# Decode-token rows taken from a full 128-token transpose, with the value broadcast and the SGU sample path moved to the upper partitions

A Trainium2 kernel in Tile, reviewed for correctness before it was run.

## The reference

~~~python
import jax, jax.numpy as jnp
from jax import lax
import numpy as np
D_MODEL = 2048
BATCH = 1
SEQ = 256
DEPTH = 2
DEC_BATCH = 8
DEC_SEQ = 1
PAST_LEN = 2048
PAGE_SIZE = 128
MIX_WIDTH = D_MODEL
N_MIXERS = 4
GROUP_WIDTH = MIX_WIDTH // N_MIXERS
POOL_WINDOWS = (2, 4, 8, 16)
POOL_GROUPS = len(POOL_WINDOWS)
POOL_CH = GROUP_WIDTH // POOL_GROUPS
POOL_BUF = max(POOL_WINDOWS) - 1
CONV_WIDTH = 3
RET_HEADS = 4
RET_HEAD_DIM = GROUP_WIDTH // RET_HEADS
RET_CHUNK = 128
ROPE_BASE = 10000.0
SGU_HEADS = 4
SGU_CH = GROUP_WIDTH // SGU_HEADS
SGU_CHUNK = 128
D_FF = ((8 * D_MODEL + 3 * 256 - 1) // (3 * 256)) * 256
IN_WIDTH = 10 * GROUP_WIDTH
NORM_EPS = 1e-6
kernel_name = 'hybrid_pool_conv_retention_sgu_step'
def rmsnorm(x, g):
    xf = x.astype(jnp.float32)
    y = xf * lax.rsqrt(jnp.mean(xf * xf, axis=-1, keepdims=True) + NORM_EPS)
    return (y * g.astype(jnp.float32)).astype(x.dtype)
def layernorm_f32(x):
    xf = x.astype(jnp.float32)
    mu = jnp.mean(xf, axis=-1, keepdims=True)
    xc = xf - mu
    return xc * lax.rsqrt(jnp.mean(xc * xc, axis=-1, keepdims=True) + NORM_EPS)
def pool_mixer(a, prev, start, w, scale):
    B, L, _ = a.shape
    ext = jnp.concatenate([prev.astype(a.dtype), a], axis=1).astype(jnp.float32)
    cs = jnp.pad(jnp.cumsum(ext, axis=1), ((0, 0), (1, 0), (0, 0)))
    end = cs[:, POOL_BUF + 1:]
    pos = start + jnp.arange(L)
    af = a.astype(jnp.float32)
    outs = []
    for gi, win in enumerate(POOL_WINDOWS):
        sl = slice(gi * POOL_CH, (gi + 1) * POOL_CH)
        lo = POOL_BUF + 1 - win
        wsum = end[..., sl] - cs[:, lo:lo + L, sl]
        cnt = jnp.minimum(pos + 1, win).astype(jnp.float32)[None, :, None]
        d = (wsum / cnt - af[..., sl]).astype(a.dtype)
        outs.append(jnp.einsum('blc,ce->ble', d, w[gi]))
    y = jnp.concatenate(outs, axis=-1) * scale
    return y, ext[:, -POOL_BUF:].astype(a.dtype)
def conv_mixer(bg, cg, hh, prev, w):
    z = cg * hh
    L = z.shape[1]
    ext = jnp.concatenate([prev.astype(z.dtype), z], axis=1)
    acc = ext[:, 0:L] * w[0]
    for kk in range(1, CONV_WIDTH):
        acc = acc + ext[:, kk:kk + L] * w[kk]
    return bg * acc, ext[:, -(CONV_WIDTH - 1):]
def rotary(x, pos):
    half = x.shape[-1] // 2
    inv = ROPE_BASE ** (-jnp.arange(half, dtype=jnp.float32) / half)
    ang = pos.astype(jnp.float32)[:, None] * inv[None, :]
    cos = jnp.cos(ang)[None, :, None, :]
    sin = jnp.sin(ang)[None, :, None, :]
    x1, x2 = x[..., :half], x[..., half:]
    return jnp.concatenate([x1 * cos - x2 * sin, x2 * cos + x1 * sin], axis=-1)
def retention(q, k, v, S0, start):
    B, L, _ = q.shape
    H, d = RET_HEADS, RET_HEAD_DIM
    pos = start + jnp.arange(L)
    f = lambda t: t.astype(jnp.float32).reshape(B, L, H, d)
    q = rotary(f(q), pos)
    k = rotary(f(k), pos) * (d ** -0.5)
    v = f(v)
    c = RET_CHUNK if L % RET_CHUNK == 0 else L
    n = L // c
    chunks = lambda t: t.reshape(B, n, c, H, d).transpose(1, 0, 3, 2, 4)
    lg = jnp.log1p(-(2.0 ** (-5.0 - jnp.arange(H, dtype=jnp.float32))))
    idx = jnp.arange(c, dtype=jnp.float32)
    diff = idx[:, None] - idx[None, :]
    decay_mask = jnp.where(diff >= 0, jnp.exp(jnp.maximum(diff, 0.0)[None] * lg[:, None, None]), 0.0)
    q_decay = jnp.exp((idx + 1.0)[None, :] * lg[:, None])[:, :, None]
    k_decay = jnp.exp((c - 1.0 - idx)[None, :] * lg[:, None])[:, :, None]
    chunk_decay = jnp.exp(c * lg)[:, None, None]
    def step(S, qkv):
        qc, kc, vc = qkv
        scores = jnp.einsum('bhid,bhjd->bhij', qc, kc) * decay_mask
        o = jnp.einsum('bhij,bhje->bhie', scores, vc) + jnp.einsum('bhid,bhde->bhie', qc * q_decay, S)
        S = chunk_decay * S + jnp.einsum('bhjd,bhje->bhde', kc * k_decay, vc)
        return S, o
    S, o = lax.scan(step, S0.astype(jnp.float32), (chunks(q), chunks(k), chunks(v)))
    o = o.transpose(1, 0, 3, 2, 4).reshape(B, L, H, d)
    return o, S
def sgu_mixer(u, v, w_s, b_s, norm_g):
    B, L, _ = u.shape
    vn = layernorm_f32(v) * norm_g.astype(jnp.float32)
    c = L if L <= SGU_CHUNK else SGU_CHUNK
    Lp = -(-L // c) * c
    vp = jnp.pad(vn, ((0, 0), (0, Lp - L), (0, 0))).reshape(B, Lp // c, c, SGU_HEADS, SGU_CH)
    tri = jnp.tril(jnp.ones((c, c), dtype=bool))
    w = jnp.where(tri[None], w_s[:, :c, :c].astype(jnp.float32), 0.0)
    bias = b_s[:, :c].astype(jnp.float32).T[None, None, :, :, None]
    mixed = jnp.einsum('hts,bnshe->bnthe', w, vp) + bias
    mixed = mixed.reshape(B, Lp, GROUP_WIDTH)[:, :L]
    y = (u.astype(jnp.float32) * mixed).astype(u.dtype)
    n_open = (L - 1) % SGU_CHUNK + 1
    return y, vn[:, L - n_open:].astype(u.dtype)
def decoder_layer(h, start, pool_prev, conv_prev, ret_prev,
                  norm1_g, w_in, pool_w, pool_scale, conv_w, ret_norm_g,
                  sgu_norm_g, sgu_w, sgu_b, w_out, norm2_g, w_gate_up, w_down):
    B, L, _ = h.shape
    xn = rmsnorm(h, norm1_g)
    p = jnp.einsum('bld,de->ble', xn, w_in)
    a, bg, cg, hh, q, k, v, g, u, vv = jnp.split(p, 10, axis=-1)
    y_a, pool_new = pool_mixer(a, pool_prev, start, pool_w, pool_scale)
    y_b, conv_new = conv_mixer(bg, cg, hh, conv_prev, conv_w)
    o, ret_new = retention(q, k, v, ret_prev, start)
    on = layernorm_f32(o).reshape(B, L, GROUP_WIDTH) * ret_norm_g.astype(jnp.float32)
    y_c = (jax.nn.silu(g.astype(jnp.float32)) * on).astype(h.dtype)
    y_d, sgu_rows = sgu_mixer(u, vv, sgu_w, sgu_b, sgu_norm_g)
    mix = jnp.concatenate([y_a, y_b, y_c, y_d], axis=-1)
    h = h + jnp.einsum('blm,md->bld', mix, w_out)
    hn = rmsnorm(h, norm2_g)
    gt, up = jnp.split(jnp.einsum('bld,df->blf', hn, w_gate_up), 2, axis=-1)
    h = h + jnp.einsum('blf,fd->bld', jax.nn.silu(gt) * up, w_down)
    return h, pool_new, conv_new, ret_new, sgu_rows
def setup_inputs(seed: int = 0) -> dict:
    key = jax.random.key(seed)
    ks = jax.random.split(key, 20)
    f32 = jnp.float32
    nrm = lambda k, shape, s: jax.random.normal(k, shape, f32) * s
    return {
        'x_prompt': nrm(ks[0], (BATCH, SEQ, D_MODEL), 1.0),
        'x_sample': nrm(ks[1], (DEC_BATCH, DEC_SEQ, D_MODEL), 1.0),
        'state_pool': nrm(ks[2], (DEPTH, DEC_BATCH, POOL_BUF, GROUP_WIDTH), 1.0),
        'state_conv': nrm(ks[3], (DEPTH, DEC_BATCH, CONV_WIDTH - 1, GROUP_WIDTH), 1.0),
        'state_ret': nrm(ks[4], (DEPTH, DEC_BATCH, RET_HEADS, RET_HEAD_DIM, RET_HEAD_DIM), 0.5),
        'norm1_g': 1.0 + nrm(ks[5], (DEPTH, D_MODEL), 0.02),
        'w_in': nrm(ks[6], (DEPTH, D_MODEL, IN_WIDTH), D_MODEL ** -0.5),
        'pool_w': nrm(ks[7], (DEPTH, POOL_GROUPS, POOL_CH, POOL_CH), POOL_CH ** -0.5),
        'pool_scale': 1.0 + nrm(ks[8], (DEPTH, GROUP_WIDTH), 0.02),
        'conv_w': nrm(ks[9], (DEPTH, CONV_WIDTH, GROUP_WIDTH), CONV_WIDTH ** -0.5),
        'ret_norm_g': 1.0 + nrm(ks[10], (DEPTH, GROUP_WIDTH), 0.02),
        'sgu_norm_g': 1.0 + nrm(ks[11], (DEPTH, GROUP_WIDTH), 0.02),
        'sgu_w': nrm(ks[12], (DEPTH, SGU_HEADS, SGU_CHUNK, SGU_CHUNK), SGU_CHUNK ** -0.5),
        'sgu_b': 1.0 + nrm(ks[13], (DEPTH, SGU_HEADS, SGU_CHUNK), 0.02),
        'w_out': nrm(ks[14], (DEPTH, MIX_WIDTH, D_MODEL), MIX_WIDTH ** -0.5),
        'norm2_g': 1.0 + nrm(ks[15], (DEPTH, D_MODEL), 0.02),
        'w_gate_up': nrm(ks[16], (DEPTH, D_MODEL, 2 * D_FF), D_MODEL ** -0.5),
        'w_down': nrm(ks[17], (DEPTH, D_FF, D_MODEL), D_FF ** -0.5),
        'final_norm_g': 1.0 + nrm(ks[18], (D_MODEL,), 0.02),
    }
def reference(x_prompt, x_sample, state_pool, state_conv, state_ret,
              norm1_g, w_in, pool_w, pool_scale, conv_w, ret_norm_g,
              sgu_norm_g, sgu_w, sgu_b, w_out, norm2_g, w_gate_up, w_down, final_norm_g):
    hp, hs = x_prompt, x_sample
    Bp = x_prompt.shape[0]
    pool_p, pool_s, conv_p, conv_s, ret_p, ret_s, sgu_p, sgu_s = [], [], [], [], [], [], [], []
    for l in range(DEPTH):
        lp = (norm1_g[l], w_in[l], pool_w[l], pool_scale[l], conv_w[l], ret_norm_g[l],
              sgu_norm_g[l], sgu_w[l], sgu_b[l], w_out[l], norm2_g[l], w_gate_up[l], w_down[l])
        hp, a1, b1, c1, d1 = decoder_layer(
            hp, 0,
            jnp.zeros((Bp, POOL_BUF, GROUP_WIDTH), x_prompt.dtype),
            jnp.zeros((Bp, CONV_WIDTH - 1, GROUP_WIDTH), x_prompt.dtype),
            jnp.zeros((Bp, RET_HEADS, RET_HEAD_DIM, RET_HEAD_DIM), jnp.float32),
            *lp)
        hs, a2, b2, c2, d2 = decoder_layer(hs, PAST_LEN, state_pool[l], state_conv[l], state_ret[l], *lp)
        pool_p.append(a1); conv_p.append(b1); ret_p.append(c1); sgu_p.append(d1)
        pool_s.append(a2); conv_s.append(b2); ret_s.append(c2); sgu_s.append(d2)
    y_prompt = rmsnorm(hp, final_norm_g)
    y_sample = rmsnorm(hs, final_norm_g)
    return (y_prompt, y_sample,
            jnp.stack(pool_p), jnp.stack(pool_s),
            jnp.stack(conv_p), jnp.stack(conv_s),
            jnp.stack(ret_p), jnp.stack(ret_s),
            jnp.stack(sgu_p), jnp.stack(sgu_s))
_drawn_inputs = setup_inputs
def setup_inputs(seed=0):
    import zlib
    import numpy as np
    out = dict(_drawn_inputs(seed))
    spreads = {}
    factors = {'pool_scale': 16.86,
     'ret_norm_g': 24.189,
     'sgu_norm_g': 7.699,
     'sgu_b': 4.404,
     'norm2_g': 3.452,
     'final_norm_g': 8.088}
    for name, (base, spread) in spreads.items():
        noise = np.random.default_rng([zlib.crc32(name.encode()), seed]).standard_normal(out[name].shape)
        drawn = base * np.exp(spread * noise) if base else spread * noise
        out[name] = __import__('jax').numpy.asarray(drawn.astype(out[name].dtype))
    for name, factor in factors.items():
        out[name] = (out[name] * factor).astype(out[name].dtype)
    return out
~~~

## The kernel before

This version passed the check below.

~~~python
from collections import deque
from contextlib import ExitStack
import numpy as np
import concourse.bass as bass
import concourse.tile as tile
from concourse import mybir
from concourse._compat import with_exitstack
F32 = mybir.dt.float32
F32R = mybir.dt.float32r
I32 = mybir.dt.int32
AF = mybir.ActivationFunctionType
ALU = mybir.AluOpType
AX = mybir.AxisListType
P = 128
L = 2
D = 2048
KD = D // P
NP = 256
NS = 8
T = NP + NS
PAST = 2048
GW = 512
NF = 44
NIN = 40
FGROUPS = ((0, 16), (16, 16), (32, 12))
EPS = 1e-6
WINDOWS = (2, 4, 8, 16)
RET_ROOT = 128.0 ** -0.5
SUB = 8
NH = 4
NR = 7
NT = 20
NRR = 33
TW = 272
TB = 88
VL = 32
LG = np.log1p(-(np.float32(2.0) ** (np.float32(-5.0) - np.arange(4, dtype=np.float32)))).astype(np.float32)
GAMMA = [float(v) for v in np.exp(LG)]
CHUNK_DECAY = [float(v) for v in np.exp(np.float32(128.0) * LG)]
C_G1, C_G2, C_PS, C_CW, C_RG, C_W0, NC_COL = 0, 16, 32, 36, 48, 52, 56
O_A, O_BG, O_CG, O_HH, O_Q, O_K, O_V, O_G, O_U, O_VV = range(0, NIN, 4)
@with_exitstack
def hybrid_step(ctx, tc, I, O):
    nc = tc.nc
    pe, ve, se, po, sy = nc.tensor, nc.vector, nc.scalar, nc.gpsimd, nc.sync
    sb = ctx.enter_context(tc.tile_pool(name="sb", bufs=1))
    pp = ctx.enter_context(tc.tile_pool(name="pp", bufs=1, space=bass.MemoryType.PSUM))
    def mk(name, shape, dt=F32):
        return sb.tile(shape, dt, tag=name, name=name)
    H4 = [mk(f"h{i}", [P, 4, T]) for i in range(4)]
    h = [H4[k // 4][:, k % 4, :] for k in range(KD)]
    XH = [mk(f"xh{k}", [P, T], F32R) for k in range(KD)]
    XL = [mk(f"xl{k}", [P, T], F32R) for k in range(KD)]
    raw = [mk(f"raw{i}", [P, SUB, P]) for i in range(NR)]
    whi = [mk(f"whi{i}", [P, SUB, P], F32R) for i in range(NH)]
    wlo = [mk(f"wlo{i}", [P, SUB, P], F32R) for i in range(NH)]
    rfree = deque(mk(f"r{i}", [P, T], F32R) for i in range(NRR))
    tfree = deque(mk(f"t{i}", [P, TW]) for i in range(NT))
    acc = [pp.tile([P, 512], F32, tag=f"acc{i}", name=f"acc{i}") for i in range(4)]
    misc = deque(pp.tile([P, 512], F32, tag=f"ms{i}", name=f"ms{i}") for i in range(4))
    tabs = mk("tabs", [P, 4, T])
    maskt = mk("maskt", [P, 4, P])
    qdec = mk("qdec", [P, 4, P])
    sq128 = mk("sq128", [P, 2, P])
    ident, cent = (sq128[:, i, :] for i in range(2))
    ccol = mk("ccol", [P, 6 + 4 * 16 + KD])
    kdec, rcnt = ccol[:, 0:4], ccol[:, 6:70].rearrange("p (g t) -> p g t", g=4)
    mean128, mean2048, gfin = ccol[:, 4:5], ccol[:, 5:6], ccol[:, 70:70 + KD]
    sel = mk("sel", [VL + NS, NS, P], F32R)
    cols = mk("cols", [P, NC_COL])
    sgrow = mk("sgrow", [P, GW])
    sbrow = mk("sbrow", [P, 4, P])
    sguw = mk("sguw", [P, 4, P])
    poolw = mk("poolw", [P, 4, P])
    exts = mk("exts", [P, 4, NS, 16])
    zs = mk("zs", [P, 4, NS, 3])
    pouts = mk("pouts", [P, 4, 15])
    couts = mk("couts", [P, 4, 2])
    ks = mk("ks", [P, 4, NS])
    qs = mk("qs", [P, 4, NS])
    vhl = mk("vhl", [VL + NS, GW], F32R)
    vhi, vlo = vhl[0:NS, :], vhl[VL:VL + NS, :]
    sst = [mk(f"sst{i}", [P, 4, P]) for i in range(3)]
    vn = [mk(f"vn{i}", [P, GW]) for i in range(2)]
    vns = mk("vns", [NS, GW])
    i8w = mk("i8w", [NS, 4, NS])
    stat = mk("stat", [P, 12])
    small = mk("small", [P, 3, 12])
    def ta():
        return tfree.popleft()
    def tf(*ts):
        tfree.extend(ts)
    def ma():
        return misc.popleft()
    def mf(*ts):
        misc.extend(ts)
    def mm(out, lhsT, rhs, start=True, stop=True):
        pe.matmul(out, lhsT, rhs, start=start, stop=stop)
    def tt(out, a, b, op, eng=None):
        (eng or ve).tensor_tensor(out=out, in0=a, in1=b, op=op)
    def stt(out, a, s, b, op0, op1):
        ve.scalar_tensor_tensor(out=out, in0=a, scalar=s, in1=b, op0=op0, op1=op1)
    def ts(out, a, s1, s2, op0, op1, eng=None):
        if s2 is None:
            (eng or ve).tensor_scalar(out=out, in0=a, scalar1=s1, scalar2=None, op0=op0)
        else:
            (eng or ve).tensor_scalar(out=out, in0=a, scalar1=s1, scalar2=s2, op0=op0, op1=op1)
    def scaled(out, a, s):
        se.activation(out, a, AF.Identity, scale=s)
    def f(ap):
        return ap.bitcast(F32)
    def rsqrt(out, m, t):
        ts(t.bitcast(I32), m.bitcast(I32), 1, None, ALU.logical_shift_right, None)
        ts(out.bitcast(I32), t.bitcast(I32), -1.0, float(0x5F3759DF), ALU.mult, ALU.add)
        for _ in range(3):
            stt(t, out, -0.5, out, ALU.mult, ALU.mult)
            tt(t, t, m, ALU.mult)
            stt(out, t, 1.5, out, ALU.add, ALU.mult)
    def split(src):
        hi, lo = rfree.popleft(), rfree.popleft()
        se.copy(hi[:], src)
        tt(lo[:], src, f(hi[:]), ALU.subtract)
        return hi, lo
    def split_ps(src, s):
        hi, lo = rfree.popleft(), rfree.popleft()
        scaled(hi[:], src, s)
        stt(lo[:], src, s, f(hi[:]), ALU.mult, ALU.subtract)
        return hi, lo
    def token_rsqrt(srcs, wcol):
        n = len(srcs)
        ps = ma()
        for c in range(3):
            cc = slice(c * TB, (c + 1) * TB)
            for i, parts in enumerate(srcs):
                for x, part in enumerate(parts):
                    mm(ps[:TB, c * n + i:c * n + i + 1], part[:, cc], wcol, x == 0, x == len(parts) - 1)
        w = 3 * n
        m, t, r = (small[:TB, q, :w] for q in range(3))
        ts(m, ps[:TB, :w], EPS, None, ALU.add, None)
        mf(ps)
        rsqrt(r, m, t)
        return r
    def token_bcast(ps, r, i, n):
        for c in range(3):
            mm(ps[:, c * TB:(c + 1) * TB], r[:, c * n + i:c * n + i + 1].to_broadcast([TB, P]), ident[:TB, :TB])
    class Rms:
        def __init__(self, second=KD - 1):
            self.parts = []
            self.second = second
            self.n = 0
        def add(self, src, eng=None):
            s = ta()
            if eng:
                tt(s[:, :T], src, src, ALU.mult, eng)
            else:
                se.activation(s[:, :T], src, AF.Square)
            if self.n in (0, self.second):
                self.parts.append(s)
            else:
                a = self.parts[-1]
                tt(a[:, :T], a[:, :T], s[:, :T], ALU.add, po if self.n < self.second else ve)
                tf(s)
            self.n += 1
        def stats(self):
            assert self.n == KD
            self.r = token_rsqrt([[p[:, :T] for p in self.parts]], mean2048)
            tf(*self.parts)
        def bcast(self, both=False):
            ps = ma()
            token_bcast(ps, self.r, 0, 1)
            r = ta()
            se.copy(r[:, :T], ps[:, :T])
            mf(ps)
            return (r, ps) if both else r
    def to_x(k, gcol):
        scaled(XH[k][:], h[k], gcol)
        stt(XL[k][:], h[k], gcol, f(XH[k][:]), ALU.mult, ALU.subtract)
    subs = []
    phases = []
    def cut(c, k0):
        n = min(SUB, c["nk"] - k0)
        c["subs"].append(len(subs))
        subs.append(dict(src=c["src"][:, k0:k0 + n, :], n=n, left=n))
    def chunk(src, nk, whole=True, **kw):
        c = dict(kw, nk=nk, src=src, subs=[], ps=None, left=nk)
        if whole:
            for k0 in range(0, nk, SUB):
                cut(c, k0)
        return c
    in_order = []
    for j in range(4):
        in_order += [O_V + j, O_K + j, O_Q + j]
    in_order += [O_VV + j for j in range(4)] + [O_U + j for j in range(4)]
    in_order += [O_G + j for j in range(4)] + [O_A + j for j in range(4)]
    for j in range(4):
        in_order += [O_CG + j, O_HH + j, O_BG + j]
    for l in range(L):
        cs = [chunk(I["w_in"][l, n], KD, l > 0, n=n) for n in in_order[:4]]
        if l == 0:
            for k0 in range(0, KD, SUB):
                for c in cs:
                    cut(c, k0)
        cs += [chunk(I["w_in"][l, n], KD, n=n) for n in in_order[4:]]
        phases.append(("in", l, 0, cs))
        phases.append(("out", l, 0, [chunk(I["w_out"][l, n], KD, n=n) for n in range(KD)]))
        for g, (f0, nf) in enumerate(FGROUPS):
            cs = []
            for ff in range(f0, f0 + nf):
                cs.append(chunk(I["w_gu"][l, ff], KD, f=ff, up=False))
                cs.append(chunk(I["w_gu"][l, NF + ff], KD, f=ff, up=True))
            phases.append(("gu", l, g, cs))
            phases.append(("dn", l, g, [chunk(I["w_dn"][l, n][:, f0:f0 + nf, :], nf, n=n) for n in range(KD)]))
    state = dict(load=0, split=0)
    def do_load(upto):
        while state["load"] < min(upto, len(subs)):
            j = state["load"]
            s = subs[j]
            sy.dma_start(out=raw[j % NR][:, :s["n"], :], in_=s["src"])
            state["load"] += 1
    def do_split(upto):
        while state["split"] < min(upto, len(subs)):
            j = state["split"]
            if j >= NH and subs[j - NH]["left"]:
                return
            do_load(j + 1)
            n = subs[j]["n"]
            src, hi, lo = raw[j % NR][:, :n, :], whi[j % NH][:, :n, :], wlo[j % NH][:, :n, :]
            se.copy(hi, src)
            tt(lo, src, f(hi), ALU.subtract)
            state["split"] += 1
            do_load(j + 1 + NR)
    accfree = deque(acc)
    tasks = []
    def step():
        for g in list(tasks):
            if next(g, "end") == "end":
                tasks.remove(g)
    def work(c, k0, k1, xs):
        if c["ps"] is None:
            c["ps"] = accfree.popleft()
        ps = c["ps"][:, :T]
        for k in range(k0, k1):
            j = c["subs"][k // SUB]
            if k == k0 or k % SUB == 0:
                do_split(j + NH)
                assert state["split"] > j
            wh, wl = whi[j % NH][:, k % SUB, :], wlo[j % NH][:, k % SUB, :]
            xh, xl = xs[k]
            mm(ps, wl, xh[:], c["left"] == c["nk"], False)
            mm(ps, wh, xl[:], False, False)
            c["left"] -= 1
            subs[j]["left"] -= 1
            mm(ps, wh, xh[:], False, c["left"] == 0)
    def run(cs, xs, evac, stats=None, bcast=None, hooks=None, defer=2):
        nk = cs[0]["nk"]
        if hooks:
            lead = len(hooks)
            for c, hook in zip(cs, hooks):
                work(c, 0, SUB, xs)
                hook()
            for i in range(lead):
                work(cs[i], SUB, nk, xs)
                if i == lead - 3:
                    stats()
                if i == lead - 2:
                    bcast()
        else:
            lead = 2
            a, b = cs[0], cs[1]
            work(a, 0, nk - 4, xs)
            if stats:
                stats()
            work(a, nk - 4, nk - defer, xs)
            work(b, 0, nk - 4, xs)
            if bcast:
                bcast()
            work(b, nk - 4, nk - defer, xs)
            work(a, nk - defer, nk, xs)
            work(b, nk - defer, nk, xs)
        late = None
        for i, c in enumerate(cs):
            if i == 1 and lead == 2:
                late = c
                continue
            if c["left"]:
                work(c, 0, nk, xs)
            for d in (late, c) if late else (c,):
                evac(d)
                accfree.append(d["ps"])
            late = None
            if i >= lead - 1:
                step()
    def layer_loads(l):
        if l == 0:
            sy.dma_start(out=maskt[:], in_=I["maskt"])
            sy.dma_start(out=qdec[:], in_=I["qdec"])
            po.dma_start(out=sel[:], in_=I["sel"].bitcast(F32R))
            se.mul(vhl[:], sq128[0:VL + NS, 0:1, 0:1].squeeze(2).to_broadcast([VL + NS, GW]), 0.0)
        if l > 0:
            sy.dma_start(out=cols[:], in_=I["cols"][l])
        sy.dma_start(out=exts[:], in_=I["s_pool"][l])
        sy.dma_start(out=zs[:], in_=I["s_conv"][l])
        sy.dma_start(out=sgrow[:], in_=I["sgrow"][l])
        sy.dma_start(out=sbrow[:], in_=I["sbrow"][l])
        sy.dma_start(out=sguw[:], in_=I["sgu_w"][l])
        sy.dma_start(out=poolw[:], in_=I["pool_w"][l])
        po.affine_select(out=sguw[:], in_=sguw[:], pattern=[[0, 4], [1, P]], compare_op=ALU.is_ge, fill=0.0,
                         base=0, channel_multiplier=-1)
        for b in range(3):
            sy.dma_start(out=sst[b][:], in_=I["s_ret"][l, :, b])
    mix = [None] * KD
    def in_phase(l, cs, rms, hooks=None):
        X = {}
        def bcast():
            r = X["r"] = rms.bcast()
            X["rt"] = []
            rt = X["rt"] = [ta() for _ in range(4)]
            for i in (2, 3, 0, 1):
                tt(rt[i][:, :T], tabs[:, i, :], r[:, :T], ALU.mult, po)
            if l == 0:
                layer_loads(0)
        kT, vT, qT, gs, ur, vvT, oT = {}, {}, {}, {}, {}, {}, {}
        def rotary(ps, out, cos, sin, sample):
            t2 = ta()
            tt(out[:, :T], ps[:, :T], cos[:, :T], ALU.mult)
            tt(t2[0:64, :T], ps[64:128, :T], sin[64:128, :T], ALU.mult)
            tt(t2[64:128, :T], ps[0:64, :T], sin[0:64, :T], ALU.mult)
            tt(out[:, :T], out[:, :T], t2[:, :T], ALU.add, po)
            po.tensor_copy(sample, out[:, NP:T])
            tf(t2)
        def evac(c):
            n = c["n"]
            ps, r = c["ps"], X["r"]
            grp, j = n // 4 * 4, n % 4
            if grp == O_K:
                kT[j] = ta()
                rotary(ps, kT[j], X["rt"][2], X["rt"][3], ks[:, j, :])
            elif grp == O_Q:
                qT[j] = ta()
                rotary(ps, qT[j], X["rt"][0], X["rt"][1], qs[:, j, :])
                if j == 3:
                    tf(*X["rt"])
                tasks.append(ret_prompt(j))
            elif grp == O_V:
                vT[j] = ta()
                tt(vT[j][:, :T], ps[:, :T], r[:, :T], ALU.mult)
            elif grp == O_VV:
                vvT[j] = ta()
                tt(vvT[j][:, :T], ps[:, :T], r[:, :T], ALU.mult)
                if j == 0:
                    tasks.append(ret_sample())
            elif grp == O_U:
                ur[j] = ta()
                tt(ur[j][:, :T], ps[:, :T], r[:, :T], ALU.mult)
                if j == 3:
                    tasks.append(sgu())
            elif grp == O_G:
                t, s = ta(), ta()
                tt(t[:, :T], ps[:, :T], r[:, :T], ALU.mult)
                se.activation(s[:, :T], t[:, :T], AF.Sigmoid)
                tt(s[:, :T], s[:, :T], t[:, :T], ALU.mult, po)
                tf(t)
                gs[j] = s
                if j == 3:
                    tasks.append(ret_norm())
            elif grp == O_A:
                e = ta()
                po.memset(e[:, 0:16], 0.0)
                tt(e[:, 16:16 + NP], ps[:, :NP], r[:, :NP], ALU.mult)
                tt(exts[:, j, :, 15], ps[:, NP:T], r[:, NP:T], ALU.mult)
                tasks.append(pool(j, e))
            elif grp == O_CG:
                t = X["cg"] = ta()
                tt(t[:, :T], ps[:, :T], r[:, :T], ALU.mult)
                tt(t[:, :T], t[:, :T], r[:, :T], ALU.mult, po)
            elif grp == O_HH:
                t, z = X["cg"], ta()
                po.memset(z[:, 0:2], 0.0)
                tt(z[:, 2:2 + NP], ps[:, :NP], t[:, :NP], ALU.mult)
                tt(zs[:, j, :, 2], ps[:, NP:T], t[:, NP:T], ALU.mult)
                y = X["ya"] = ta()
                cw = [cols[:, C_CW + 3 * j + i:C_CW + 3 * j + i + 1] for i in range(3)]
                ts(y[:, :NP], z[:, 0:NP], cw[0], None, ALU.mult, None)
                stt(y[:, :NP], z[:, 1:1 + NP], cw[1], y[:, :NP], ALU.mult, ALU.add)
                stt(y[:, :NP], z[:, 2:2 + NP], cw[2], y[:, :NP], ALU.mult, ALU.add)
                ts(y[:, NP:T], zs[:, j, :, 0], cw[0], None, ALU.mult, None)
                stt(y[:, NP:T], zs[:, j, :, 1], cw[1], y[:, NP:T], ALU.mult, ALU.add)
                stt(y[:, NP:T], zs[:, j, :, 2], cw[2], y[:, NP:T], ALU.mult, ALU.add)
                po.tensor_copy(couts[:, j, :], z[:, NP:NP + 2])
                tt(y[:, :T], y[:, :T], r[:, :T], ALU.mult, po)
                tf(t, z)
            else:
                y = X["ya"]
                tt(y[:, :T], ps[:, :T], y[:, :T], ALU.mult)
                mix[12 + j] = split(y[:, :T])
                tf(y)
                if j == 3:
                    po.dma_start(out=O["conv_p"][l], in_=couts[:])
                    po.dma_start(out=O["conv_s"][l], in_=zs[:])
                    tf(r)
        def pool(j, e):
            win = WINDOWS[j]
            s, w = e, 1
            while w < win:
                o = ta()
                lo = 2 * w - 1
                tt(o[:, lo:TW], s[:, lo:TW], s[:, lo - w:TW - w], ALU.add)
                if s is not e:
                    tf(s)
                s, w = o, 2 * w
            d, t = ta(), ta()
            stt(d[:, :NP], s[:, 16:TW], 1.0 / win, e[:, 16:TW], ALU.mult, ALU.subtract)
            tt(t[:, 0:16], s[:, 16:32], rcnt[:, j, :], ALU.mult)
            tt(d[:, 0:16], t[:, 0:16], e[:, 16:32], ALU.subtract)
            ve.tensor_reduce(out=t[:, 16:24], in_=exts[:, j, :, 16 - win:16], axis=AX.X, op=ALU.add)
            stt(d[:, NP:T], t[:, 16:24], 1.0 / win, exts[:, j, :, 15], ALU.mult, ALU.subtract)
            po.tensor_copy(pouts[:, j, :], e[:, TW - 15:TW])
            tf(s, e, t)
            if j == 3:
                po.dma_start(out=O["pool_p"][l], in_=pouts[:])
                po.dma_start(out=O["pool_s"][l], in_=exts[:])
            yield
            yield
            ps = ma()
            mm(ps[:, :T], poolw[:, j, :], d[:, :T])
            mix[4 + j] = split_ps(ps[:, :T], cols[:, C_PS + j:C_PS + j + 1])
            mf(ps)
            tf(d)
        def ret_prompt(j):
            yield
            yield
            a, b = ma(), ma()
            for c in range(2):
                cc = slice(c * P, (c + 1) * P)
                pe.transpose(a[:, c * P:(c + 1) * P], kT[j][:, cc], ident)
                pe.transpose(a[:, 256 + c * P:256 + (c + 1) * P], vT[j][:, cc], ident)
                mm(b[:, cc], kT[j][:, cc], qT[j][:, cc])
            mm(b[0:NS, 256:384], vT[j][:, NP:T], ident)
            kd, vt, sc, qd = ta(), ta(), ta(), ta()
            tt(sc[:, :NP].rearrange("p (c t) -> p c t", c=2), b[:, :NP].rearrange("p (c t) -> p c t", c=2),
               maskt[:, j, :].unsqueeze(1).to_broadcast([P, 2, P]), ALU.mult)
            se.copy(vt[:, :NP], a[:, 256:512])
            ts(kd[:, :NP], a[:, 0:256], kdec[:, j:j + 1], None, ALU.mult, None)
            se.copy(vhi[:, j * P:(j + 1) * P], b[0:NS, 256:384])
            tt(vlo[:, j * P:(j + 1) * P], b[0:NS, 256:384], f(vhi[:, j * P:(j + 1) * P]), ALU.subtract)
            tt(qd[:, :P], qT[j][:, P:NP], qdec[:, j, :], ALU.mult, po)
            mf(a, b)
            tf(kT[j], vT[j], qT[j])
            yield
            a, b = ma(), ma()
            mm(a[:, 0:P], vt[:, 0:P], sc[:, 0:P])
            mm(b[:, 0:P], kd[:, 0:P], vt[:, 0:P])
            mm(b[:, P:NP], kd[:, P:NP], vt[:, P:NP])
            s1 = ta()
            oT[j] = ta()
            se.copy(s1[:, 0:P], b[:, 0:P])
            stt(s1[:, P:NP], s1[:, 0:P], CHUNK_DECAY[j], b[:, P:NP], ALU.mult, ALU.add)
            po.dma_start(out=O["ret_p"][l, :, j], in_=s1[:, P:NP])
            mf(b)
            tf(kd)
            yield
            mm(a[:, P:NP], vt[:, P:NP], sc[:, P:NP], True, False)
            mm(a[:, P:NP], s1[:, 0:P], qd[:, :P], False, True)
            se.copy(oT[j][:, :NP], a[:, :NP])
            mf(a)
            tf(vt, sc, qd, s1)
        def ret_sample():
            yield
            yield
            yield
            ob = None
            for b in range(NS + 1):
                if b > 0:
                    if ob is None:
                        ob = ma()
                    S = sst[(b - 1) % 3]
                    for j in range(4):
                        mm(ob[:, j * NS + b - 1:j * NS + b], S[:, j, :], qs[:, j, b - 1:b])
                    po.dma_start(out=O["ret_s"][l, :, b - 1], in_=S[:])
                    if b + 2 < NS:
                        sy.dma_start(out=S[:], in_=I["s_ret"][l, :, b + 2])
                if b < NS:
                    S = sst[b % 3]
                    vb = ma()
                    mm(vb[:], sel[:, b, :], vhl[:])
                    for j in range(4):
                        se.mul(S[:, j, :], S[:, j, :], GAMMA[j])
                        stt(S[:, j, :], vb[:, j * P:(j + 1) * P], ks[:, j, b:b + 1], S[:, j, :], ALU.mult, ALU.add)
                    mf(vb)
                yield
            for j in range(4):
                se.copy(oT[j][:, NP:T], ob[:, j * NS:(j + 1) * NS])
            mf(ob)
        def ret_norm():
            sq, xc = {}, {}
            yield
            for j in range(4):
                yield
                ps = ma()
                mm(ps[:, :T], cent, oT[j][:, :T])
                sq[j], xc[j] = ta(), ta()
                se.activation(sq[j][:, :T], ps[:, :T], AF.Square)
                se.copy(xc[j][:, :T], ps[:, :T])
                mf(ps)
                tf(oT[j])
            yield
            rn = token_rsqrt([[sq[j][:, :T]] for j in range(4)], mean128)
            tf(*sq.values())
            yield
            for j in range(4):
                yield
                ps = ma()
                token_bcast(ps, rn, j, 4)
                t = xc[j]
                tt(t[:, :T], ps[:, :T], t[:, :T], ALU.mult)
                mf(ps)
                stt(t[:, :T], t[:, :T], cols[:, C_RG + j:C_RG + j + 1], gs[j][:, :T], ALU.mult, ALU.mult)
                mix[8 + j] = split(t[:, :T])
                tf(t, gs[j])
        def sgu():
            yield
            tt(i8w[:], ident[0:NS, 0:NS].unsqueeze(1).to_broadcast([NS, 4, NS]),
               cols[0:NS, C_W0:C_W0 + 4].unsqueeze(2).to_broadcast([NS, 4, NS]), ALU.mult)
            for c, n, dst in ((0, P, vn[0]), (1, P, vn[1]), (2, NS, vns)):
                yield
                pc = ma()
                for j in range(4):
                    if c < 2:
                        pe.transpose(pc[:, j * P:(j + 1) * P], vvT[j][:, c * P:(c + 1) * P], ident)
                    else:
                        mm(pc[0:NS, j * P:(j + 1) * P], vvT[j][:, NP:T], ident)
                st, mv, m, t, r = stat[:n, 0:6], stat[:n, 6:8], stat[:n, 8:9], stat[:n, 9:10], stat[:n, 10:11]
                ve.bn_stats(out=st, in_=pc[:n, :])
                ve.bn_aggr(out=mv, in_=st)
                ts(m, mv[:, 1:2], EPS, None, ALU.add, None)
                rsqrt(r, m, t)
                ts(dst[:n, :], pc[:n, :], mv[:, 0:1], r, ALU.subtract, ALU.mult)
                mf(pc)
                tt(dst[:n, :], dst[:n, :], sgrow[:n, :], ALU.mult, po)
            tf(*vvT.values())
            po.dma_start(out=O["sgu_p"][l], in_=vn[1][:])
            po.dma_start(out=O["sgu_s"][l], in_=vns[:])
            yield
            for j in range(4):
                yield
                ps = ma()
                hh = slice(j * P, (j + 1) * P)
                mm(ps[:, 0:P], vn[0][:, hh], sguw[:, j, :])
                mm(ps[:, P:NP], vn[1][:, hh], sguw[:, j, :])
                mm(ps[:, NP:T], vns[:, hh], i8w[:, j, :])
                y = ta()
                tt(y[:, :NP].rearrange("p (c t) -> p c t", c=2), ps[:, :NP].rearrange("p (c t) -> p c t", c=2),
                   sbrow[:, j, :].unsqueeze(1).to_broadcast([P, 2, P]), ALU.add)
                ts(y[:, NP:T], ps[:, NP:T], sbrow[:, j, 0:1], None, ALU.add, None)
                tt(y[:, :T], y[:, :T], ur[j][:, :T], ALU.mult)
                mix[j] = split(y[:, :T])
                mf(ps)
                tf(y, ur[j])
        run(cs, list(zip(XH, XL)), evac, rms.stats, bcast, hooks)
        assert not tasks
    def out_phase(l, cs):
        rms = Rms()
        def evac(c):
            n = c["n"]
            tt(h[n], h[n], c["ps"][:, :T], ALU.add)
            to_x(n, cols[:, C_G2 + n:C_G2 + n + 1])
            rms.add(h[n])
        run(cs, mix, evac)
        for pair in mix:
            rfree.extend(pair)
        return rms
    def gu_phase(cs, rms, r2):
        act = []
        X = {"r": r2}
        def bcast():
            X["r"] = rms.bcast()
        def evac(c):
            r = X["r"]
            if not c["up"]:
                t, s = ta(), ta()
                tt(t[:, :T], c["ps"][:, :T], r[:, :T], ALU.mult)
                se.activation(s[:, :T], t[:, :T], AF.Sigmoid)
                tt(s[:, :T], s[:, :T], t[:, :T], ALU.mult, po)
                tt(s[:, :T], s[:, :T], r[:, :T], ALU.mult, po)
                tf(t)
                X["s"] = s
            else:
                s = X["s"]
                tt(s[:, :T], c["ps"][:, :T], s[:, :T], ALU.mult)
                act.append(split(s[:, :T]))
                tf(s)
        if rms is None:
            run(cs, list(zip(XH, XL)), evac)
        else:
            run(cs, list(zip(XH, XL)), evac, rms.stats, bcast)
        return act, X["r"]
    def dn_phase(l, cs, act, last):
        rms = Rms() if last else None
        def evac(c):
            n = c["n"]
            tt(h[n], h[n], c["ps"][:, :T], ALU.add)
            if last:
                if l + 1 < L:
                    to_x(n, cols[:, C_G1 + n:C_G1 + n + 1])
                rms.add(h[n])
                if l + 1 == L:
                    scaled(h[n], h[n], gfin[:, n:n + 1])
        run(cs, act, evac)
        for pair in act:
            rfree.extend(pair)
        return rms
    with tc.manual_schedule():
        se.dma_start(out=cols[:], in_=I["cols"][0])
        state["load"] = state["split"] = 1
        src = subs[0]["src"]
        for k in (0, 4):
            sy.dma_start(out=raw[0][:, k:k + 4, :], in_=src[:, k:k + 4])
            sy.dma_start(out=H4[k // 4][:, 0:2], in_=I["x"][:, k:k + 2])
            sy.dma_start(out=H4[k // 4][:, 2:4], in_=I["x"][:, k + 2:k + 4])
        do_load(4)
        sy.dma_start(out=H4[2][:], in_=I["x"][:, 8:12])
        sy.dma_start(out=H4[3][:], in_=I["x"][:, 12:16])
        do_load(NR)
        sy.dma_start(out=ccol[:], in_=I["ccol"])
        sy.dma_start(out=sq128[:], in_=I["sq128"])
        sy.dma_start(out=tabs[:], in_=I["tabs"])
        rms = Rms(10)
        def xs_in(a, b):
            for k in range(a, b):
                to_x(k, cols[:, C_G1 + k:C_G1 + k + 1])
        def sums(a, b):
            for k in range(a, b):
                rms.add(h[k], po if k < 6 else None)
        for k in (0, 4):
            kk = slice(k, k + 4)
            se.copy(whi[0][:, kk, :], raw[0][:, kk, :])
            tt(wlo[0][:, kk, :], raw[0][:, kk, :], f(whi[0][:, kk, :]), ALU.subtract)
            xs_in(k, k + 4)
        sums(0, 6)
        do_split(3)
        sums(6, 7)
        do_split(NH)
        sums(7, 8)
        hooks = [lambda: xs_in(8, 12), lambda: xs_in(12, 16), lambda: sums(8, 13), lambda: sums(13, 16)]
        act = r2 = None
        for kind, l, g, cs in phases:
            if kind == "in":
                in_phase(l, cs, rms, hooks if l == 0 else None)
            elif kind == "out":
                rms = out_phase(l, cs)
                if l + 1 < L:
                    layer_loads(l + 1)
            elif kind == "gu":
                act, r2 = gu_phase(cs, rms if g == 0 else None, r2)
            else:
                last = g == len(FGROUPS) - 1
                rms = dn_phase(l, cs, act, last)
                if last:
                    tf(r2)
        rms.stats()
        r, ps = rms.bcast(True)
        for k in range(KD):
            on_pool = k in (4, 8, 12, 15)
            tt(h[k], h[k], (r if on_pool else ps)[:, :T], ALU.mult, po if on_pool else ve)
        for k0, k1 in ((0, 1), (1, 3), (3, 4), (4, 6), (6, 8), (8, 10), (10, 12), (12, 14), (14, 16)):
            sy.dma_start(out=O["y"][:, k0:k1], in_=H4[k0 // 4][:, k0 % 4:k0 % 4 + k1 - k0])
def _constants():
    f4 = np.float32
    half = 64
    inv = (f4(10000.0) ** (-np.arange(half, dtype=f4) / f4(half))).astype(f4)
    pos = np.concatenate([np.arange(NP), np.full(NS, PAST)]).astype(f4)
    ang = (pos[:, None] * inv[None, :]).astype(f4).astype(np.float64)
    cos, sin = np.cos(ang).T, np.sin(ang).T
    c = np.concatenate([cos, cos], 0)
    s = np.concatenate([sin, -sin], 0)
    tabs = np.stack([c, s, c * RET_ROOT, s * RET_ROOT], 1).astype(f4)
    idx = np.arange(P, dtype=np.float64)
    lg = LG.astype(np.float64)
    diff = idx[None, :] - idx[:, None]
    maskt = np.where(diff[:, None, :] >= 0, np.exp(np.maximum(diff, 0.0)[:, None, :] * lg[None, :, None]), 0.0).astype(f4)
    qdec = np.broadcast_to(np.exp((idx + 1.0)[None, :] * lg[:, None])[None], (P, 4, P)).astype(f4)
    kdec = np.exp((P - 1.0 - idx)[:, None] * lg[None, :])
    rcnt = np.stack([1.0 / np.minimum(np.arange(16) + 1, w) for w in WINDOWS])
    eye = np.eye(P)
    sq128 = np.stack([eye, eye - 1.0 / P], 1).astype(f4)
    sel = np.zeros((VL + NS, NS, P), f4)
    sel[:NS] = sel[VL:] = np.eye(NS)[:, :, None]
    ccol = np.concatenate([kdec, np.full((P, 1), 1.0 / P), np.full((P, 1), 1.0 / D), np.broadcast_to(rcnt.reshape(1, 64), (P, 64))], 1).astype(f4)
    return dict(tabs=tabs, maskt=maskt, qdec=qdec, sq128=sq128, sel=sel), ccol
def _layout(v):
    f4 = np.float32
    a = {}
    x = np.concatenate([v["x_prompt"][0], v["x_sample"][:, 0]], 0)
    a["x"] = x.T.reshape(KD, P, T).transpose(1, 0, 2)
    def tiles(w):
        k, n = w.shape[1] // P, w.shape[2] // P
        return w.reshape(L, k, P, n, P).transpose(0, 3, 2, 1, 4)
    a["w_in"] = tiles(v["w_in"])
    order = [12, 13, 14, 15, 0, 1, 2, 3, 8, 9, 10, 11, 4, 5, 6, 7]
    a["w_out"] = tiles(v["w_out"])[:, :, :, order]
    a["w_gu"] = tiles(v["w_gate_up"])
    a["w_dn"] = tiles(v["w_down"])
    def cols(w):
        return w.reshape(L, -1, P).transpose(0, 2, 1)
    cw = v["conv_w"].reshape(L, 3, 4, P).transpose(0, 3, 2, 1).reshape(L, P, 12)
    w0 = np.broadcast_to(v["sgu_w"][:, None, :, 0, 0], (L, P, 4))
    a["cols"] = np.concatenate([cols(v["norm1_g"]), cols(v["norm2_g"]), cols(v["pool_scale"]), cw,
                                cols(v["ret_norm_g"]), w0], 2)
    a["sgrow"] = np.broadcast_to(v["sgu_norm_g"][:, None], (L, P, GW))
    a["sbrow"] = np.broadcast_to(v["sgu_b"][:, None], (L, P, 4, P))
    a["sgu_w"] = v["sgu_w"].transpose(0, 3, 1, 2)
    a["pool_w"] = v["pool_w"].transpose(0, 2, 1, 3)
    sp = v["state_pool"].reshape(L, NS, 15, 4, P).transpose(0, 4, 3, 1, 2)
    a["s_pool"] = np.concatenate([sp, np.zeros((L, P, 4, NS, 1), f4)], 4)
    sc = v["state_conv"].reshape(L, NS, 2, 4, P).transpose(0, 4, 3, 1, 2)
    a["s_conv"] = np.concatenate([sc, np.zeros((L, P, 4, NS, 1), f4)], 4)
    a["s_ret"] = v["state_ret"].transpose(0, 3, 1, 2, 4)
    consts, ccol = _constants()
    a.update(consts)
    gf = v["final_norm_g"].reshape(KD, P).T
    a["ccol"] = np.concatenate([ccol, gf], 1)
    return {k: np.ascontiguousarray(w) for k, w in a.items()}
_OUTS = {
    "y": (P, KD, T),
    "pool_p": (L, P, 4, 15),
    "pool_s": (L, P, 4, NS, 16),
    "conv_p": (L, P, 4, 2),
    "conv_s": (L, P, 4, NS, 3),
    "ret_p": (L, P, 4, P),
    "ret_s": (L, P, NS, 4, P),
    "sgu_p": (L, P, GW),
    "sgu_s": (L, NS, GW),
}
def kernel(**inputs):
    import concourse.bacc as bacc
    from concourse.bass_utils import run_bass_kernel_spmd
    arrays = _layout({k: np.asarray(w) for k, w in inputs.items()})
    nc = bacc.Bacc("TRN2", target_bir_lowering=False, num_devices=1)
    I = {k: nc.dram_tensor(f"in_{k}", w.shape, mybir.dt.from_np(w.dtype), kind="ExternalInput").ap()
         for k, w in arrays.items()}
    O = {k: nc.dram_tensor(f"out_{k}", s, F32, kind="ExternalOutput").ap() for k, s in _OUTS.items()}
    with tile.TileContext(nc) as tc:
        hybrid_step(tc, I, O)
    res = run_bass_kernel_spmd(nc, [{f"in_{k}": w for k, w in arrays.items()}], core_ids=[0]).results[0]
    o = {k: np.asarray(res[f"out_{k}"]) for k in _OUTS}
    y = o["y"].transpose(2, 1, 0).reshape(T, D)
    y_prompt = np.ascontiguousarray(y[:NP]).reshape(1, NP, D)
    y_sample = np.ascontiguousarray(y[NP:]).reshape(NS, 1, D)
    pool_p = o["pool_p"].transpose(0, 3, 2, 1).reshape(L, 1, 15, GW)
    pool_s = o["pool_s"][..., 1:].transpose(0, 3, 4, 2, 1).reshape(L, NS, 15, GW)
    conv_p = o["conv_p"].transpose(0, 3, 2, 1).reshape(L, 1, 2, GW)
    conv_s = o["conv_s"][..., 1:].transpose(0, 3, 4, 2, 1).reshape(L, NS, 2, GW)
    ret_p = np.ascontiguousarray(o["ret_p"].transpose(0, 2, 1, 3)).reshape(L, 1, 4, P, P)
    ret_s = np.ascontiguousarray(o["ret_s"].transpose(0, 2, 3, 1, 4))
    sgu_p = o["sgu_p"].reshape(L, 1, P, GW)
    sgu_s = o["sgu_s"].reshape(L, NS, 1, GW)
    return (y_prompt, y_sample, pool_p, pool_s, conv_p, conv_s, ret_p, ret_s, sgu_p, sgu_s)
~~~

## The change

The eight decode tokens are the last eight of 264 columns, so transposing columns 136 to 263 puts them in partitions 120 to 127. This replaces the small fp32 identity matmuls with ordinary PE transposes, for both the retention values and the SGU rows. The value hi and lo parts now sit in partitions 96–127 and 64–95 of a full-height tile. A compact [128, 8] selector, broadcast along its free dimension, picks and sums the two rows, and the SGU sample matmul selects its rows with a full-height scaled identity.

~~~diff
--- before.py
+++ after.py
@@ -32,9 +32,10 @@
 NT = 20
 NRR = 33
 TW = 272
 TB = 88
-VL = 32
+S0 = P - NS
+R0, R1 = 96, 64
 LG = np.log1p(-(np.float32(2.0) ** (np.float32(-5.0) - np.arange(4, dtype=np.float32)))).astype(np.float32)
 GAMMA = [float(v) for v in np.exp(LG)]
 CHUNK_DECAY = [float(v) for v in np.exp(np.float32(128.0) * LG)]
 C_G1, C_G2, C_PS, C_CW, C_RG, C_W0, NC_COL = 0, 16, 32, 36, 48, 52, 56
@@ -65,9 +66,9 @@
     ident, cent = (sq128[:, i, :] for i in range(2))
     ccol = mk("ccol", [P, 6 + 4 * 16 + KD])
     kdec, rcnt = ccol[:, 0:4], ccol[:, 6:70].rearrange("p (g t) -> p g t", g=4)
     mean128, mean2048, gfin = ccol[:, 4:5], ccol[:, 5:6], ccol[:, 70:70 + KD]
-    sel = mk("sel", [VL + NS, NS, P], F32R)
+    sel = mk("sel", [P, NS], F32R)
     cols = mk("cols", [P, NC_COL])
     sgrow = mk("sgrow", [P, GW])
     sbrow = mk("sbrow", [P, 4, P])
     sguw = mk("sguw", [P, 4, P])
@@ -77,14 +78,14 @@
     pouts = mk("pouts", [P, 4, 15])
     couts = mk("couts", [P, 4, 2])
     ks = mk("ks", [P, 4, NS])
     qs = mk("qs", [P, 4, NS])
-    vhl = mk("vhl", [VL + NS, GW], F32R)
-    vhi, vlo = vhl[0:NS, :], vhl[VL:VL + NS, :]
+    vhl = mk("vhl", [P, GW], F32R)
+    vhi, vlo = vhl[R0:P, :], vhl[R1:R0, :]
     sst = [mk(f"sst{i}", [P, 4, P]) for i in range(3)]
     vn = [mk(f"vn{i}", [P, GW]) for i in range(2)]
-    vns = mk("vns", [NS, GW])
-    i8w = mk("i8w", [NS, 4, NS])
+    vns = mk("vns", [P, GW])
+    i8w = mk("i8w", [P, 4, NS])
     stat = mk("stat", [P, 12])
     small = mk("small", [P, 3, 12])
     def ta():
         return tfree.popleft()
@@ -294,9 +295,10 @@
         if l == 0:
             sy.dma_start(out=maskt[:], in_=I["maskt"])
             sy.dma_start(out=qdec[:], in_=I["qdec"])
             po.dma_start(out=sel[:], in_=I["sel"].bitcast(F32R))
-            se.mul(vhl[:], sq128[0:VL + NS, 0:1, 0:1].squeeze(2).to_broadcast([VL + NS, GW]), 0.0)
+            se.mul(vhl[:], sq128[:, 0, 0:1].to_broadcast([P, GW]), 0.0)
+            po.memset(vns[:], 0.0)
         if l > 0:
             sy.dma_start(out=cols[:], in_=I["cols"][l])
         sy.dma_start(out=exts[:], in_=I["s_pool"][l])
         sy.dma_start(out=zs[:], in_=I["s_conv"][l])
@@ -434,16 +436,16 @@
                 cc = slice(c * P, (c + 1) * P)
                 pe.transpose(a[:, c * P:(c + 1) * P], kT[j][:, cc], ident)
                 pe.transpose(a[:, 256 + c * P:256 + (c + 1) * P], vT[j][:, cc], ident)
                 mm(b[:, cc], kT[j][:, cc], qT[j][:, cc])
-            mm(b[0:NS, 256:384], vT[j][:, NP:T], ident)
+            pe.transpose(b[:, 256:384], vT[j][:, T - P:T], ident)
             kd, vt, sc, qd = ta(), ta(), ta(), ta()
             tt(sc[:, :NP].rearrange("p (c t) -> p c t", c=2), b[:, :NP].rearrange("p (c t) -> p c t", c=2),
                maskt[:, j, :].unsqueeze(1).to_broadcast([P, 2, P]), ALU.mult)
             se.copy(vt[:, :NP], a[:, 256:512])
             ts(kd[:, :NP], a[:, 0:256], kdec[:, j:j + 1], None, ALU.mult, None)
-            se.copy(vhi[:, j * P:(j + 1) * P], b[0:NS, 256:384])
-            tt(vlo[:, j * P:(j + 1) * P], b[0:NS, 256:384], f(vhi[:, j * P:(j + 1) * P]), ALU.subtract)
+            se.copy(vhi[:, j * P:(j + 1) * P], b[R0:P, 256:384])
+            tt(vlo[:, j * P:(j + 1) * P], b[R0:P, 256:384], f(vhi[:, j * P:(j + 1) * P]), ALU.subtract)
             tt(qd[:, :P], qT[j][:, P:NP], qdec[:, j, :], ALU.mult, po)
             mf(a, b)
             tf(kT[j], vT[j], qT[j])
             yield
@@ -481,9 +483,9 @@
                         sy.dma_start(out=S[:], in_=I["s_ret"][l, :, b + 2])
                 if b < NS:
                     S = sst[b % 3]
                     vb = ma()
-                    mm(vb[:], sel[:, b, :], vhl[:])
+                    mm(vb[:], sel[:, b:b + 1].to_broadcast([P, P]), vhl[:])
                     for j in range(4):
                         se.mul(S[:, j, :], S[:, j, :], GAMMA[j])
                         stt(S[:, j, :], vb[:, j * P:(j + 1) * P], ks[:, j, b:b + 1], S[:, j, :], ALU.mult, ALU.add)
                     mf(vb)
@@ -518,29 +520,26 @@
                 mix[8 + j] = split(t[:, :T])
                 tf(t, gs[j])
         def sgu():
             yield
-            tt(i8w[:], ident[0:NS, 0:NS].unsqueeze(1).to_broadcast([NS, 4, NS]),
-               cols[0:NS, C_W0:C_W0 + 4].unsqueeze(2).to_broadcast([NS, 4, NS]), ALU.mult)
-            for c, n, dst in ((0, P, vn[0]), (1, P, vn[1]), (2, NS, vns)):
+            tt(i8w[:], ident[:, S0:P].unsqueeze(1).to_broadcast([P, 4, NS]),
+               cols[:, C_W0:C_W0 + 4].unsqueeze(2).to_broadcast([P, 4, NS]), ALU.mult)
+            for t0, q0, dst in ((0, 0, vn[0]), (P, 0, vn[1]), (T - P, R0, vns)):
                 yield
                 pc = ma()
                 for j in range(4):
-                    if c < 2:
-                        pe.transpose(pc[:, j * P:(j + 1) * P], vvT[j][:, c * P:(c + 1) * P], ident)
-                    else:
-                        mm(pc[0:NS, j * P:(j + 1) * P], vvT[j][:, NP:T], ident)
-                st, mv, m, t, r = stat[:n, 0:6], stat[:n, 6:8], stat[:n, 8:9], stat[:n, 9:10], stat[:n, 10:11]
-                ve.bn_stats(out=st, in_=pc[:n, :])
+                    pe.transpose(pc[:, j * P:(j + 1) * P], vvT[j][:, t0:t0 + P], ident)
+                st, mv, m, t, r = (stat[q0:, a:b] for a, b in ((0, 6), (6, 8), (8, 9), (9, 10), (10, 11)))
+                ve.bn_stats(out=st, in_=pc[q0:, :])
                 ve.bn_aggr(out=mv, in_=st)
                 ts(m, mv[:, 1:2], EPS, None, ALU.add, None)
                 rsqrt(r, m, t)
-                ts(dst[:n, :], pc[:n, :], mv[:, 0:1], r, ALU.subtract, ALU.mult)
+                ts(dst[q0:, :], pc[q0:, :], mv[:, 0:1], r, ALU.subtract, ALU.mult)
                 mf(pc)
-                tt(dst[:n, :], dst[:n, :], sgrow[:n, :], ALU.mult, po)
+                tt(dst[q0:, :], dst[q0:, :], sgrow[q0:, :], ALU.mult, po)
             tf(*vvT.values())
             po.dma_start(out=O["sgu_p"][l], in_=vn[1][:])
-            po.dma_start(out=O["sgu_s"][l], in_=vns[:])
+            po.dma_start(out=O["sgu_s"][l], in_=vns[S0:, :])
             yield
             for j in range(4):
                 yield
                 ps = ma()
@@ -682,10 +681,10 @@
     kdec = np.exp((P - 1.0 - idx)[:, None] * lg[None, :])
     rcnt = np.stack([1.0 / np.minimum(np.arange(16) + 1, w) for w in WINDOWS])
     eye = np.eye(P)
     sq128 = np.stack([eye, eye - 1.0 / P], 1).astype(f4)
-    sel = np.zeros((VL + NS, NS, P), f4)
-    sel[:NS] = sel[VL:] = np.eye(NS)[:, :, None]
+    sel = np.zeros((P, NS), f4)
+    sel[S0:] = sel[R0 - NS:R0] = np.eye(NS)
     ccol = np.concatenate([kdec, np.full((P, 1), 1.0 / P), np.full((P, 1), 1.0 / D), np.broadcast_to(rcnt.reshape(1, 64), (P, 64))], 1).astype(f4)
     return dict(tabs=tabs, maskt=maskt, qdec=qdec, sq128=sq128, sel=sel), ccol
 def _layout(v):
     f4 = np.float32
~~~

## The check

The check is the build for the chip, then a run in the instruction-level simulator with its race detector on. The run must end, and the outputs must be finite and agree with the reference within bounds. The ways it can end:

A. it passes
B. a data race: two accesses to the same memory (SBUF, PSUM or DRAM) that nothing orders, a PSUM bank conflict among them
C. a semaphore race: a wait that different increments can meet, or an increment or clear that is not ordered with a wait and can change what the wait sees
D. deadlock or hang: instructions wait on each other for ever, whether the build finds the cycle, the simulator stops, or the run times out
E. NaN or inf turns up in an output or on the way
F. wrong values: finite, but they differ from the reference by more than the check allows
G. a read of memory that was never written or still holds another tile's data, or an access out of bounds
H. the build refuses the kernel: no space, an operand or instruction that the hardware rules do not allow, or a check of the builder such as low-precision accumulation
I. the chip stops the program with an error

## The review, before the run

**Row arithmetic.** `T - P` is 136, so sample s (column 256+s) lands in row 120+s, and `S0 = P - NS` is 120. The copy into `vhi` keeps rows 96–127. The subtraction writes rows 96–127 of `b` into `vhl[64:96]`, so the lo part of sample s is in row 88+s. The host sets `sel[S0:] = sel[R0 - NS:R0] = np.eye(NS)`, which is rows 120–127 and 88–95. Hi plus lo of the right sample is selected.

**Rows that are not samples.** `vhl` rows 64–87 and 96–119 hold finite prompt values and meet zero selector rows. Rows 0–63 are zeroed by `se.mul(vhl[:], ...)` over all 128 partitions and are never written again, so layer 1 is covered too.

In `vns`, rows 0–95 come from `po.memset(vns[:], 0.0)`. Rows 96–119 are normalised prompt tokens, finite. `i8w` is `ident[:, S0:P]` times `cols`, so it is zero outside rows 120–127. `cols` carries the w0 entries on all 128 rows because the host broadcasts them to `(L, P, 4)`. No NaN or unwritten byte enters the K=128 matmul.

**Transpose sources.** `vT[j]` and `vvT[j]` are written over `[:, :T]`, so columns 136–263 exist. Both are freed only after the transposes are emitted.

**PSUM.** The new transpose writes `b[:, 256:384]`, beside the score columns `b[:, :256]`. Each write in that bank is a complete group, so clearing written-bits harms no open accumulation. ScalarE and VectorE both read `b`, as before. Tile orders same-bank pairs, and `mf(a, b)` comes after the last read. `pc[q0:, :]` is read by VectorE alone.

**Partition rules.** Compute operands in the moved path start at 0, 64 or 96, and those starting at 64 or 96 span 32 rows. The lo subtraction has one PSUM input and one SBUF input, both at 96, with output at 64. The Trainium skill's VectorE page describes a hang that needs two SBUF inputs in different quadrants. That does not arise here or in the `i8w` product, whose inputs both start at 0. Only the `sgu_s` DMA starts at partition 120, and for a plain copy like this one a DMA is not bound by compute-operand starts.

**Task order.** `ret_prompt(3)` fills `vhl` at the step after VV1. `ret_sample` first reads it at the step after VV3. The yields are unchanged, and Tile tracks the cross-layer reuse of `vhl`, `vns` and `i8w`.

**SGU statistics.** `stat[96:]`, `pc[96:]`, `dst[96:]` and `sgrow[96:]` all agree in start and height. `bn_stats` covers 512 columns as before. The output DMA takes `vns[S0:, :]`, eight rows in sample order.

**Space and names.** The selector shrinks from 4 KiB to 32 bytes per partition. The other enlarged tiles already reserved their bytes on every partition. No use of `VL` remains.

**Numerics.** A transpose moves fp32 values, and the selector multiplies by 1.0 or 0. The hi/lo split is unchanged.

**Least trusted place.** This is `mm(vb[:], sel[:, b:b+1].to_broadcast([P, P]), vhl[:])`. It is the only float32r matmul with a zero-step stationary operand, and its start moves by 4 bytes with b. `token_bcast` already uses a zero-step stationary operand, but in plain fp32. The start is element-aligned, the output is 512 contiguous columns, and the moving operand is contiguous. The TensorE page of the Trainium skill allows fast weight load for column steps from -1,023 to 1,024, which includes 0. No rule shown forbids the form, but a builder restriction peculiar to float32r would surface here.

Chances: A 86%, B 2%, C 1%, D 1%, E 1%, F 2%, G 1%, H 5%, I 1%.

Forecast: A

## The result

The version passed the check. It also gave the right result on a Trainium2 chip.

## Why

**The eight sample rows.** `T - P` is 136, so transposing `vT[j][:, T - P:T]` puts column 256+s in row 120+s. `vhi` is `vhl[R0:P]`, so the high part stays in row 120+s. The subtraction reads `b[R0:P, 256:384]` and writes `vhl[R1:R0]`, which moves row 120+s to row 88+s.

The host line `sel[S0:] = sel[R0 - NS:R0] = np.eye(NS)` sets rows 120–127 and 88–95. Column b of the selector therefore adds the high and low parts of sample b. Had the low rows been set at `R1:R1 + NS`, the low part of a prompt token would have been added to the sample's high part, a finite but wrong value.

**The other rows.** The contraction now covers all 128 partitions, so every row must hold a finite number even where its weight is zero.

- In `vhl`, rows 64–127 are written for each j by `ret_prompt(j)`. Rows 0–63 hold only what `se.mul(vhl[:], sq128[:, 0, 0:1].to_broadcast([P, GW]), 0.0)` wrote.
- In `vns`, rows 0–95 come from `po.memset(vns[:], 0.0)` and rows 96–127 from the third trip of the `sgu` loop.

Both clears run once, at l == 0. That suffices, because nothing later writes rows 0–63 of `vhl` or rows 0–95 of `vns`. Without either clear, never-written bytes would meet zero weights.

**The scaled identity.** `i8w` is `ident[:, S0:P]` times the w0 columns. It is w0 at row 120+s, column s, and zero elsewhere. The product needs w0 on rows 120–127, and the host's `np.broadcast_to(..., (L, P, 4))` puts it on all rows. The store `in_=vns[S0:, :]` takes the same eight rows.

**Order.** The step after O_Q+3 takes `ret_prompt(3)` to its first yield, the one after O_VV+0 to its second, and the one after O_VV+1 fills the last quarter of `vhl`. `ret_sample` is appended at O_VV+0, spends three steps on yields, and issues its first selector matmul after O_VV+3. The read therefore follows all four writes in code order, and Tile supplies the waits. A read placed ahead of them in layer 0 would have used the cleared rows, and samples would have lost their value term.

**PSUM.** The new transpose into `b[:, 256:384]` shares a bank with the two score products. Each is a complete group, so clearing written-bits there breaks no open sum. `mf(a, b)` comes after the last read in code order. Had one score product been a group left open across the transpose, its partial sum could have been overwritten.

**Partition starts.** The compute slices begin at 0, 64 or 96. Where rows 120–127 are needed alone, they are reached by zero weights or by a DMA. A compute slice starting at 120 was not run, so the result does not say whether the build would take one.

**The zero-step selector.** `sel[:, b:b + 1].to_broadcast([P, P])` as a float32r stationary operand was the open question. The build accepted it, and both runs gave right values for all eight offsets and both layers.

**Not settled.** No run leaves out a clear, so its outcome is not shown. The margin to the allowed error and the effect on run time are not shown.

## On a chip

A simulator pass leaves open whether the hardware takes the zero-step float32r weight load and the moved-partition subtraction as the simulator models them; the reported Trainium2 run answered that with a right result. As for the written-bits a previous kernel left, which the Trainium skill's page "PSUM — Partial Sum Buffer" says persist within a process, the selector and SGU sample matmuls use `mm`'s default `start=True`, which by that page clears them, while the `pe.transpose` calls show no flag.

## The review in hindsight

The forecast was right. Two steps decided it. The first was the row arithmetic, which matched rows 120+s and 88+s to `sel[S0:] = sel[R0 - NS:R0] = np.eye(NS)`. The second was the accounting for rows that are not samples, "No NaN or unwritten byte enters the K=128 matmul", which traced rows 0–63 of `vhl` and rows 0–95 of `vns` to their one-time clears and noted, for `vhl`, that nothing writes those rows again.

The count of yields, from O_VV+1 to O_VV+3, also holds when redone. The place named as least trusted, the zero-step float32r stationary operand, was a fair choice. The earlier kernel used that form only in plain fp32, and no printed rule closed the gap, so the 5% on a build refusal was reasonable.

One step was thinner than the rest. "a DMA is not bound by compute-operand starts" was stated without a rule or an earlier line to support it; the build and run bear it out for `vns[S0:, :]`.

## What to carry to other kernels

When a matmul's contraction is widened so that zero weights pick out a few rows, account for every row of both operands: each must hold a finite value on every layer or trip. When rows move, carry one concrete index from the source column through each slice to the host-built selector and the output store. When a buffer is cleared only once, check that no later write touches the rows that still rely on the clear.
